# A change to a kernel

A Trainium2 kernel in Tile for eight cores. Each change is traced through the code before it is run; then its result is given, and at the end why.

## The inputs

From the reference program:

~~~python
D_MODEL = 1024
BATCH = 1
SEQ = 512
DEPTH = 2
CTX_LEN = 256
GRID_W = 64
RWKV_HEAD_DIM = 64
RWKV_DIM = D_MODEL
RWKV_HEADS = RWKV_DIM // RWKV_HEAD_DIM
DECAY_LORA = 64
ICLR_LORA = 64
GATE_LORA = 128
CONV_DIM = D_MODEL // 2
CONV_WIDTH = 31
SGU_DIM = D_MODEL // 2
SGU_GROUPS = 8
CHUNK = 128
D_FF = ((8 * D_MODEL // 3 + 255) // 256) * 256
N_BRANCH = 3
NORM_EPS = 1e-6
LN_EPS = 1e-5
GN_EPS = 64e-5
OFF_R = 0
OFF_K = OFF_R + RWKV_DIM
OFF_V = OFF_K + RWKV_DIM
OFF_WF = OFF_V + RWKV_DIM
OFF_WB = OFF_WF + DECAY_LORA
OFF_AF = OFF_WB + DECAY_LORA
OFF_AB = OFF_AF + ICLR_LORA
OFF_G = OFF_AB + ICLR_LORA
RWKV_COLS = OFF_G + GATE_LORA
OFF_CONV = RWKV_COLS
OFF_SGU = OFF_CONV + 2 * CONV_DIM
OFF_GATE = OFF_SGU + 2 * SGU_DIM
P_IN = OFF_GATE + N_BRANCH * D_MODEL
kernel_name = "hybrid_rwkv7_conformer_sgu_prefix_dit"
~~~

The reference program's inputs, by name, type and shape, before any split over the cores:

~~~text
x: bfloat16 [1, 512, 1024]
c: bfloat16 [1, 1024]
ctx: bfloat16 [1, 256, 1024]
c_ctx: bfloat16 [1024]
w_mod: bfloat16 [2, 1024, 6144]
b_mod: bfloat16 [2, 6144]
norm1_g: bfloat16 [2, 1024]
norm2_g: bfloat16 [2, 1024]
w_in: bfloat16 [2, 1024, 8576]
rwkv_shift: bfloat16 [2, 3, 3456]
rwkv_w0: bfloat16 [2, 2, 1024]
rwkv_w_up: bfloat16 [2, 2, 64, 1024]
rwkv_a0: bfloat16 [2, 2, 1024]
rwkv_a_up: bfloat16 [2, 2, 64, 1024]
rwkv_g_up: bfloat16 [2, 128, 1024]
rwkv_k_k: bfloat16 [2, 1024]
rwkv_k_a: bfloat16 [2, 1024]
rwkv_r_k: bfloat16 [2, 1024]
rwkv_gn_g: bfloat16 [2, 1024]
rwkv_gn_b: bfloat16 [2, 1024]
rwkv_out: bfloat16 [2, 1024, 1024]
conv_dw: bfloat16 [2, 31, 512]
conv_dw_b: bfloat16 [2, 512]
conv_ln_g: bfloat16 [2, 512]
conv_ln_b: bfloat16 [2, 512]
conv_out: bfloat16 [2, 512, 1024]
sgu_ln_g: bfloat16 [2, 512]
sgu_ln_b: bfloat16 [2, 512]
sgu_w: bfloat16 [2, 8, 128, 128]
sgu_b: bfloat16 [2, 8, 128]
sgu_out: bfloat16 [2, 512, 1024]
w_merge: bfloat16 [2, 1024, 1024]
ffn_w_in: bfloat16 [2, 1024, 5632]
ffn_w_out: bfloat16 [2, 2816, 1024]
final_norm_g: bfloat16 [1024]
~~~

## The kernel

This version passes the check below. Parts that the changes do not touch are left out, as marked.

~~~python
import ml_dtypes
import numpy as np
import concourse.bass as bass
from concourse import mybir
from concourse.masks import make_identity
AF = mybir.ActivationFunctionType
OP = mybir.AluOpType
F32 = mybir.dt.float32
BF = mybir.dt.bfloat16
I32 = mybir.dt.int32
ds = bass.ds
ALL = ("core_a", "core_b", "hbm")
GROUPS = [list(range(8))]
E05 = 0.6065306597126334
def input_shard_spec():
    return {
        "x": (None, ALL, None),
        "ctx": (None, ALL, None),
        "rwkv_w0": (None, None, ALL),
        "rwkv_w_up": (None, None, None, ALL),
        "rwkv_a0": (None, None, ALL),
        "rwkv_a_up": (None, None, None, ALL),
# ... lines 23 to 35 left out
def _dbg(name, ap):
    pass
def kernel(tc, ins, outs):
# ... lines 39 to 41 left out
    V, A, G, PE, SP = nc.vector, nc.scalar, nc.gpsimd, nc.tensor, nc.sync
    from contextlib import ExitStack
    es = ExitStack()
    with es:
# ... lines 46 to 51 left out
        def ps(tag, shape, dt=F32):
            return pp.tile(shape, dt, name="ps_" + tag, tag=tag)
        nosync = mybir.DependencyInfo(mybir.DependencyClass.NoSync, mybir.DependencyReason.DATA)
        def mmg(mms):
            first = None
            for o, lh, rh in mms:
                i = PE.matmul(o, lhsT=lh, rhs=rh, start=first is None, stop=True, skip_group_check=True)
                if first is None:
                    first = i
                else:
                    tc.add_manual_dep(i.ins, first.ins.name, nosync, reason="bank clear first")
            return i
        epst = cp.tile([128, 1], F32, name="epst")
        V.memset(epst[:], 64e-5)
        HC = 64.0 / 9
        def inv_sqrt(o, x):
            oi, xi = o.bitcast(I32), x.bitcast(I32)
            w = rp.tile([128, 96], F32, name="nw")[0:o.shape[0], 0:o.shape[1]]
            V.tensor_scalar(oi, xi, 1, None, OP.arith_shift_right)
            yield V.tensor_scalar(oi, oi, -1.0, 1597463007.0, OP.mult, OP.add)
            yield V.tensor_tensor(w, o, o, OP.mult)
            yield V.tensor_tensor(w, w, x, OP.mult)
            yield V.scalar_tensor_tensor(w, w, -10.0 / 3, w, OP.add, OP.mult)
            yield V.scalar_tensor_tensor(o, w, 5.0, o, OP.add, OP.mult)
        def newton(o, x):
            for _ in inv_sqrt(o, x):
                pass
        def rsq(o, i, e):
            x = rp.tile([128, 96], F32, name="nx")[0:o.shape[0], 0:o.shape[1]]
            V.tensor_scalar(x, i, e, HC, OP.add, OP.mult)
            newton(o, x)
        sync = mybir.DependencyInfo(mybir.DependencyClass.Sync, mybir.DependencyReason.DATA)
        def after(dmas, ins):
            for q in dmas:
                tc.add_manual_dep(q.ins, ins.ins.name, sync, reason="keep bulk loads off the exchanges")
        warm = cp.tile([128, 1], F32, name="warm")
        def preload(f, ins):
            with tc.issue_after(ins.ins):
                act(warm[:], epst[:], f)
        def keep_warm(n, ins, cols=512):
            t = ps("mm", [128, 512])
            first = None
            for _ in range(n):
                x_ = PE.matmul(t[:, 0:cols], lhsT=ones[:], rhs=smask[:].rearrange("p c t -> p (c t)")[:, 0:cols], start=True, stop=True)
                if first is None:
                    first = x_
                    after([x_], ins)
                else:
                    tc.add_manual_dep(x_.ins, first.ins.name, nosync, reason="in one run")
        def pad2(t):
            return t.rearrange("p h (a f) -> p (h a) f", a=2)[:, 0:4:3, :]
        def act(o, i, f, **k):
            return A.activation(o, i, f, **k)
        def collective(out_ap, in_ap, **pat):
            with tc.collective(replica_groups=GROUPS, shared_outs=[out_ap], sems=1) as cc:
                (recv,) = cc.sems
                inc = cc.remote_dma_broadcast_einops(out_ap, in_ap, remote_sem=recv, **pat)
                cc.wait_inc(recv, 16, acquire=[out_ap])
        def gather_h(o, i):
            cut = [(o[:, :, h * 4:h * 4 + 4, :].rearrange("p r k t -> p r (k t)"), i[:, h * 4:h * 4 + 4, :].rearrange("p k t -> p (k t)")) for h in range(2)]
            with tc.collective(replica_groups=GROUPS, shared_outs=[x[0] for x in cut], sems=2) as cc:
                for (d_, s_), sem in zip(cut, cc.sems):
                    cc.remote_dma_broadcast_einops(d_, s_, remote_sem=sem, repeat="R p f -> S p R f")
                for (d_, s_), sem in zip(cut, cc.sems):
                    cc.wait_inc(sem, 16, acquire=[d_])
        xin = ap.tile([96, 1024], BF, name="xin", tag="R1")
        SP.dma_start(out=xin[0:32, :], in_=ins["ctx"][0, :, :])
        SP.dma_start(out=xin[32:96, :], in_=ins["x"][0, :, :])
        crow = cp.tile([16, 128], BF, name="crow")
        SP.dma_start(out=crow[0:8, :], in_=ins["c"][0, :].rearrange("(k p) -> k p", p=128))
        SP.dma_start(out=crow[8:16, :], in_=ins["c_ctx"][:].rearrange("(k p) -> k p", p=128))
        wm = [wp.tile([128, 8, 6, 128], BF, name=f"wm{l}", tag=f"X{l}") for l in range(2)]
        def load_mod(l, j):
            return SP.dma_start(out=wm[l][:, :, j, :], in_=ins["w_mod"][l].rearrange("(k p) c -> p k c", p=128)[:, :, ds(j * 1024 + pid * 128, 128)])
        load_mod(0, 1)
        load_mod(0, 0)
        def load_layer(l, behind=None):
            W, q = {}, []
            src = ins["w_in"][l].rearrange("(k p) c -> p k c", p=128)
            t = wp.tile([128, 8, 816], BF, name=f"win{l}", tag="win")
# ... lines 132 to 141 left out
        def load_late(l, W):
            src, t, q = ins["w_in"][l].rearrange("(k p) c -> p k c", p=128), W["win"], []
            t2 = wp.tile([128, 8, 256], BF, name=f"wcs{l}", tag="wcs")
            for i, o in enumerate((3456, 4480, 3968, 4992)):
                q.append(SP.dma_start(out=t2[:, :, i * 64:(i + 1) * 64], in_=src[:, :, ds(o + pid * 64, 64)]))
            W["wcs"] = t2
            if l == 0:
                after(q, h0i)
            else:
                load_gates(l, W)
        def load_gates(l, W):
            src, t = ins["w_in"][l].rearrange("(k p) c -> p k c", p=128), W["win"]
            return [SP.dma_start(out=t[:, :, 432 + i * 128:432 + (i + 1) * 128], in_=src[:, :, ds(5504 + i * 1024 + pid * 128, 128)]) for i in range(3)]
        def load_out(l, W):
            q = []
            t = wp.tile([128, 8, 1024], BF, name=f"wcso{l}", tag="X1")
            q.append(SP.dma_start(out=t[:, 0:4, :], in_=ins["conv_out"][l].rearrange("(r p) d -> p r d", p=128)))
            q.append(SP.dma_start(out=t[:, 4:8, :], in_=ins["sgu_out"][l].rearrange("(r p) d -> p r d", p=128)))
            W["cso"] = t
            t = wp.tile([128, 8, 1024], BF, name=f"wro{l}", tag="X0")
            q.append(SP.dma_start(out=t[:], in_=ins["rwkv_out"][l].rearrange("(r p) d -> p r d", p=128)))
            W["ro"] = t
            return q
        def load_merge(l, W):
            t = wp.tile([128, 8, 1024], BF, name=f"wmg{l}", tag="X2")
            SP.dma_start(out=t[:], in_=ins["w_merge"][l].rearrange("(r p) d -> p r d", p=128))
            W["mg"] = t
        def load_ffn_in(l, W):
            t = wp.tile([128, 8, 704], BF, name=f"wfi{l}", tag="win")
            src = ins["ffn_w_in"][l].rearrange("(k p) c -> p k c", p=128)
            W["fi"] = t
            return [SP.dma_start(out=t[:, :, 0:352], in_=src[:, :, ds(pid * 352, 352)]),
                    SP.dma_start(out=t[:, :, 352:704], in_=src[:, :, ds(2816 + pid * 352, 352)])]
        def load_ffn_out(l, W, i):
            src = ins["ffn_w_out"][l].rearrange("(r q) d -> q r d", q=352)
            W.setdefault("fo", {})
            n = min(128, 352 - i * 128)
            t = wp.tile([128, 8, 1024], BF, name=f"wfo{l}_{i}", tag=("X1", "X0", "X2")[i])
            W["fo"][i] = t
            return SP.dma_start(out=t[0:n, :, :], in_=src[i * 128:i * 128 + n, :, :])
        brow = cp.tile([12, 128], BF, name="brow")
        for l in range(2):
            A.dma_start(out=brow[l * 6:l * 6 + 6, :], in_=ins["b_mod"][l].rearrange("(j c) -> j c", j=6)[:, ds(pid * 128, 128)])
        idb = cp.tile([128, 128], BF, name="idb")
        make_identity(nc, idb[:])
        ones = cp.tile([128, 128], BF, name="ones")
        V.memset(ones[:], 1.0 / 1024)
        smask = cp.tile([128, 6, 129], BF, name="smask")
        V.memset(smask[:], 1.0)
        V.memset(smask[:, :, 0:1], 0.0)
        xT = ap.tile([128, 8, 96], F32, name="xT")
        for hf in range(2):
            t = ps("mm", [128, 4, 96], BF)
# ... lines 195 to 197 left out
        amod = cp.tile([128, 2, 2, 2, 8], F32, name="amod")
        hg = cp.tile([128, 2, 2, 8], F32, name="hg")
        def derive_amod(l, wh):
            for s in range(2):
                V.scalar_tensor_tensor(
                    amod[:, l, wh, s, :], modv(l, 1 + 3 * wh, s), 1.0,
                    pT[:, base["n1" if wh == 0 else "n2"] + l * 8:base["n1" if wh == 0 else "n2"] + l * 8 + 8],
                    OP.add, OP.mult)
        SL = ((0, 32, 1), (32, 96, 0))
        def rms_mod(dst, l, wh, final=False, plain=False, t0=0):
            n = 96 - t0
            sq = r1.tile([128, 8, 96], BF, name="sq", tag="ba")
            xa = r1.tile([128, 8, 96], F32, name="xa", tag="fa")
            t = ps("mm", [128, 96])
# ... lines 212 to 222 left out
            rstd = rp.tile([128, 96], F32, name="rstd", tag="rs")
# ... lines 224 to 238 left out
        csil = cp.tile([16, 128], BF, name="csil")
        preload(AF.Sigmoid, act(csil[:], crow[:], AF.Silu))
        t = ps("mm", [128, 16], BF)
        PE.transpose(t[:], csil[:], idb[0:16, 0:16])
        sc = cp.tile([128, 2, 8], BF, name="sc")
        V.tensor_copy(sc[:], t[:].rearrange("p (s k) -> p s k", s=2))
        def modulation(items, name):
            own = cp.tile([128, len(items), 2], F32, name="own" + name)
            full = cp.tile([128, 8, len(items), 2], F32, name="mod" + name)
            pm = ps("mm", [128, len(items), 2])
# ... lines 249 to 258 left out
        bT = cp.tile([128, 12], F32, name="bT")
        t = ps("mm", [128, 12], BF)
        PE.transpose(t[:], brow[:], idb[0:12, 0:12])
        V.tensor_copy(bT[:], t[:])
        def modv(l, j, s, k=slice(0, 8)):
            full, i = mods[(l, j)]
            return full[:, k, i, s]
        one1 = cp.tile([1, 128], BF, name="one1")
        V.memset(one1[:], 1.0)
        oi = list(modulation([(0, 0), (0, 1)], "a"))[-1]
        hown0 = ap.tile([128, 8, 96], BF, name="hown", tag="hown")
        h0i = rms_mod(hown0, 0, 0, plain=True)
        H0 = ap.tile([128, 8, 8, 96], BF, name="H", tag="H")
        gather_h(H0, hown0)
        prow = cp.tile([128, 128], BF, name="prow")
        crw = cp.tile([128, 128], BF, name="crw")
# ... lines 275 to 278 left out
        def prows(name, src, n):
            base[name] = pos[0]
            (A if name in ("n1", "sh_k", "w0", "a0") else SP).dma_start(out=prow[pos[0]:pos[0] + n, :], in_=src)
            pos[0] += n
# ... lines 283 to 303 left out
        srow = cp.tile([1, 2, 64 + 64 + 128], BF, name="srow")
# ... lines 305 to 307 left out
        sguw = cp.tile([128, 2, 128], BF, name="sguw")
        SP.dma_start(out=sguw[:], in_=ins["sgu_w"].rearrange("l g p q -> p (l g) q"))
        wup = cp.tile([128, 2, 128], BF, name="wup")
        SP.dma_start(out=wup[:], in_=ins["rwkv_w_up"].rearrange("l d k c -> (d k) l c"))
        aup = cp.tile([128, 2, 128], BF, name="aup")
        SP.dma_start(out=aup[:], in_=ins["rwkv_a_up"].rearrange("l d k c -> (d k) l c"))
        gup = cp.tile([128, 2, 128], BF, name="gup")
        SP.dma_start(out=gup[:], in_=ins["rwkv_g_up"].rearrange("l k c -> k l c"))
        ones512 = cp.tile([128, 128], BF, name="ones512")
        V.memset(ones512[:], 1.0 / 512)
        bo = cp.tile([128, 128], BF, name="bo")
        bo64 = cp.tile([128, 128], BF, name="bo64")
# ... lines 320 to 324 left out
        cen = cp.tile([128, 128], BF, name="cen")
# ... lines 326 to 341 left out
        gmask = cp.tile([128, 2, 512], BF, name="gmask")
        lmask = cp.tile([128, 7, 256], BF, name="lmask")
        pT = cp.tile([128, 128], F32, name="pT")
        t = ps("mm", [128, 128], BF)
# ... lines 346 to 348 left out
        def pc(name, i):
            return pT[:, base[name] + i:base[name] + i + 1]
        omka = cp.tile([128, 2], F32, name="omka")
        V.tensor_scalar(omka[:], pT[:, base["k_a"]:base["k_a"] + 2], -1.0, 1.0, OP.mult, OP.add)
        ork = cp.tile([128, 2, 128], BF, name="ork")
        for l in range(2):
            V.tensor_scalar(ork[:, l, :], bo[:], pc("r_k", l), None, OP.mult)
        cT = cp.tile([128, 96], F32, name="cT")
        idd = cp.tile([128, 64], BF, name="idd")
        dwd = cp.tile([128, 24, 64], BF, name="dwd")
        dwi = lambda l, j: j // 2 if l == 0 else 16 + (j - 8) // 2
        swT = cp.tile([128, 2, 128], BF, name="swT")
        lng = cp.tile([128, 2], F32, name="lng")
        sgb = cp.tile([128, 2, 128], F32, name="sgb")
        lbb = cp.tile([128, 2, 128], BF, name="lbb")
        def late_params():
            after([SP.dma_start(out=gmask[:], in_=nc.inline_tensor(gm.astype(ml_dtypes.bfloat16), name="gmaskc")[:]),
                   SP.dma_start(out=lmask[:], in_=nc.inline_tensor(lm.reshape(128, 7, 256).astype(ml_dtypes.bfloat16), name="lmaskc")[:])], hm)
            t = ps("mm", [128, 96], BF)
            PE.transpose(t[:], crw[0:96, :], idb[0:96, 0:96])
            V.tensor_copy(cT[:], t[:])
            V.tensor_tensor(idd[:], idb[:, 0:64], idb[:, 64:128], OP.add)
            for ll in range(2):
                for j in (range(0, 31, 2) if ll == 0 else range(8, 23, 2)):
                    G.tensor_scalar(dwd[:, dwi(ll, j), :], idd[:], cT[:, ll * 31 + j:ll * 31 + j + 1], 0.5, OP.mult, OP.mult)
# ... lines 374 to 376 left out
                t = ps("mm", [128, 128], BF)
                PE.transpose(t[:], sguw[:, ll, :], idb[:])
                A.copy(swT[:, ll, :], t[:])
                t = ps("mm", [128, 128])
                PE.matmul(t[:, 0:64], lhsT=one1[:], rhs=srow[:, ll, 0:64], start=True, stop=True)
                V.tensor_copy(lbb[:, ll, 64:128], t[:, 0:64])
                t = ps("mm", [128, 128])
                PE.matmul(t[:, 0:1], lhsT=srow[:, ll, 0:128], rhs=one1[:, 0:1], start=True, stop=True)
                V.tensor_copy(lng[:, ll:ll + 1], t[:, 0:1])
                t = ps("mm", [128, 128])
# ... lines 387 to 389 left out
        Wst = ap.tile([128, 2, 6, 128], BF, name="Wst")
        G.memset(Wst[:], 0.0)
        Vz = ap.tile([128, 6, 2, 128], BF, name="Vz")
        G.memset(Vz[:], 0.0)
        vbz = ap.tile([128, 6, 128], BF, name="vbz")
        G.memset(vbz[:], 0.0)
        Az = ap.tile([128, 3, 4, 128], BF, name="Az")
        G.memset(Az[:], 0.0)
        MVz = ap.tile([128, 3, 4, 128], BF, name="MVz")
        G.memset(MVz[:], 0.0)
        S1 = upadL = upadC = upadV = sbv = cs_u = None
        for l in range(2):
            last = l == 1
            W = W0 if l == 0 else load_layer(l)
            if l == 0:
                H = H0
# ... lines 406 to 414 left out
            else:
                hown = ap.tile([128, 8, 96], BF, name="hown", tag="hown")
                li = rms_mod(hown, l, 0)
                keep_warm(10, li)
                H = ap.tile([128, 8, 8, 96], BF, name="H", tag="H")
                gather_h(H, hown)
            _dbg(f"H{l}", H)
            projs, updma = [], None
            def proj(w, c0, m, seg, tag="mm"):
                n = 512 if seg == 1 else 256
                t = ps(tag, [m, 8, n // 8])
                a, b = (32, 96) if seg == 1 else (0, 32)
                for k in range(8):
                    pji = PE.matmul(t[:], lhsT=w[:, k, c0:c0 + m], rhs=H[:, :, k, a:b], start=(k == 0), stop=(k == 7))
                projs.append(pji)
                return t[:].rearrange("p r t -> p (r t)")
            load_late(l, W)
            win, wcs = W["win"], W["wcs"]
            SEG = ((0, 0, 256, 1), (1, 256, 768, 259))
            segs = (SEG[1],) if last else SEG
            la = 256 if last else 0
            def conv_sgu():
                nonlocal updma, S1, upadL, upadC, upadV, sbv, cs_u
                S1 = ap.tile([128, 4, 8, 96], BF, name="S1", tag="S1")
                upad = ap.tile([128, 1408], BF, name="upad", tag="upad")
                G.memset(upad[:], 0.0)
                upadL = upad[:, 0:752].rearrange("p (r t) -> p r t", r=8)
                upadC = upad[:, 752:752 + 286]
                upadV = upad[:].rearrange("p (r t) -> p r t", t=64)
                if last:
                    V.memset(S1[:, :, :, 0:32], 0.0)
                sbv = ap.tile([128, 768], BF, name="sbv", tag="sbv")
                cs_u = ap.tile([128, 768], BF, name="cs_u", tag="cs_u")
                for seg, a, b, o in segs:
                    n = b - a
                    ta = proj(wcs, 0, 128, seg, "g")
                    tb = proj(wcs, 128, 128, seg, "g")
                    act(sbv[0:64, a:b], tb[0:64, :], AF.Tanh, scale=0.5)
                    A.copy(sbv[64:128, a:b], tb[64:128, :])
                    V.tensor_copy(cs_u[64:128, a:b], ta[64:128, :])
                    sb = sbv[0:64, a:b]
                    if seg == 0:
                        V.scalar_tensor_tensor(upadC[0:64, 15:271], sb, 1.0, ta[0:64, :], OP.add, OP.mult)
                    elif l == 0:
                        V.scalar_tensor_tensor(upadL[0:64, :, 15:79], sb.rearrange("p (r t) -> p r t", r=8), 1.0, ta[0:64, :].rearrange("p (r t) -> p r t", r=8), OP.add, OP.mult)
                    else:
                        V.scalar_tensor_tensor(upadV[0:64, 7:15, :], sb.rearrange("p (r t) -> p r t", r=8), 1.0, ta[0:64, :].rearrange("p (r t) -> p r t", r=8), OP.add, OP.mult)
                    if seg == 0:
                        SP.dma_start(out=upad[64:128, 752:1037], in_=upad[0:64, 753:1038])
                    elif l == 0:
                        updma = SP.dma_start(out=upad[64:128, 0:751], in_=upad[0:64, 1:752])
                    else:
                        SP.dma_start(out=upad[64:128, 0:1344], in_=upad[0:64, 64:1408])
            zs = {}
            for nm in ("l", "k", "v", "r"):
                c0 = {"r": 0, "k": 128, "v": 256, "l": 384}[nm]
                m = 48 if nm == "l" else 128
                skip = last and nm == "r"
                zp = rp.tile([128, 772], BF, name="zp")
                for c in (0, 257, 258, 771):
                    V.memset(zp[0:m, c:c + 1], 0.0)
                z = ap.tile([128, 768], BF, name="z_" + nm)
                if skip:
                    G.memset(z[:, 0:256], 0.0)
                for seg, a, b, o in SEG:
                    if skip and seg == 0:
                        continue
                    t = proj(win, c0, m, seg)
                    A.copy(zp[0:m, o:o + b - a], t)
                    n = b - a
                    t1 = rp.tile([128, 512], BF, name="t1")
                    t2 = rp.tile([128, 512], BF, name="t2")
# ... lines 487 to 491 left out
                if nm == "l":
                    lo3 = ap.tile([128, 3, 768], BF, name="lo3")
# ... lines 494 to 505 left out
            th0 = lo3[:, 0, :]
            thi = act(th0, th0, AF.Tanh)
            if l == 0:
                after(load_gates(l, W), zk_i)
                after([load_mod(0, j) for j in range(2, 6)] + [load_mod(1, j) for j in range(6)], updma)
            sgs, avs = [], []
            for d in range(2):
                sg = r1.tile([128, 6, 129], F32, name="sg", tag="f" + "ac"[d])
                av = r1.tile([128, 768], BF, name="av", tag="b" + "ab"[d])
                V.memset(sg[:, :, 0:1], 0.0)
                for seg, a, b, o in SEG:
                    n = b - a
                    t = ps("x", [128, 512])
                    PE.matmul(t[:, 0:n], lhsT=wup[d * 64:(d + 1) * 64, l, :], rhs=th0[d * 64:(d + 1) * 64, a:b], start=True, stop=True)
                    act(sg[:, a // 128:b // 128, 1:129], t[:, 0:n].rearrange("p (c t) -> p c t", t=128), AF.Sigmoid, bias=pc("w0", l * 2 + d))
                    t = ps("x", [128, 512])
                    PE.matmul(t[:, 0:n], lhsT=aup[d * 64:(d + 1) * 64, l, :], rhs=lo3[d * 64:(d + 1) * 64, 1, a:b], start=True, stop=True)
                    lsig = act(av[:, a:b], t[:, 0:n], AF.Sigmoid, bias=pc("a0", l * 2 + d))
                sgs.append(sg)
                avs.append(av)
            gsig = lo3[:, 2, :]
            kx = ap.tile([128, 768], BF, name="kx", tag="kx")
            V.tensor_scalar(kx[:], zk[:], pc("k_k", l), None, OP.mult)
            ksq = r1.tile([128, 768], BF, name="ksq", tag="bc")
            act(ksq[:], kx[:], AF.Square)
            kk = ap.tile([128, 768], BF, name="kk", tag="kk")
            n12 = ps("x", [128, 6, 2])
            for c in range(6):
                PE.matmul(n12[:, c, :], lhsT=ksq[:, c * 128:(c + 1) * 128], rhs=bo[:, 0:128:64], start=True, stop=True)
            x12 = rp.tile([128, 12], F32, name="x12")
            V.tensor_scalar(x12[:], n12[:].rearrange("p c h -> p (c h)"), 1e-24, HC, OP.max, OP.mult)
            y12 = rp.tile([128, 12], F32, name="y12")
            newton(y12[:], x12[:])
            ye = r1.tile([128, 12, 64], BF, name="ye", tag="bd")
# ... lines 540 to 553 left out
            big = wp.tile([128, 8192], BF, name="big", tag="X2")
            c6 = lambda x: x.rearrange("p (c t) -> p c t", c=6)
            for d in range(2):
                sg, av = sgs[d], avs[d]
                cf = r1.tile([128, 6, 129], F32, name="cf", tag="f" + "bd"[d])
                V.tensor_tensor_scan(cf[:].rearrange("p c t -> p (c t)"), smask[:].rearrange("p c t -> p (c t)"), sg[:].rearrange("p c t -> p (c t)"), 0.0, OP.mult, OP.add)
                mid = rp.tile([128, 6], F32, name="mid")
                V.tensor_copy(mid[:], cf[:, :, 64])
                g0 = rp.tile([128, 6], F32, name="g0")
                V.tensor_tensor(g0[:], cf[:, :, 128], mid[:], OP.subtract)
                gl = rp.tile([128, 6], F32, name="gl")
# ... lines 565 to 572 left out
                gam = ap.tile([128, 6], F32, name=f"gam{d}")
                with tc.issue_after(lsig.ins):
                    act(gam[:], gl[:], AF.Exp, scale=-E05)
                V.tensor_tensor(cf[:], cf[:], mid[:].unsqueeze(2).to_broadcast([128, 6, 129]), OP.subtract)
                ex, inc = cf[:, :, 0:128], cf[:, :, 1:129]
                if d == 0:
                    ea = r1.tile([128, 6, 128], BF, name="ea", tag="bc")
                    eb = r1.tile([128, 6, 128], BF, name="eb", tag="bd")
                    er = r1.tile([128, 6, 128], BF, name="er", tag="be")
                else:
                    ea = rp.tile([128, 772], BF, name="zp")[:, 0:768].rearrange("p (c t) -> p c t", c=6)
                    eb = rp.tile([128, 772], BF, name="zp")[:, 0:768].rearrange("p (c t) -> p c t", c=6)
                    er = ap.tile([128, 8, 96], BF, name="er", tag="hown")[:].rearrange("p k t -> p (k t)").rearrange("p (c t) -> p c t", c=6)
                es_ = ExitStack()
                es_.enter_context(tc.issue_after(lsig.ins))
                if d == 0:
                    exps += [act(ea[:], ex, AF.Exp, scale=-E05), act(eb[:], inc, AF.Exp, scale=E05), act(er[:], inc, AF.Exp, scale=-E05)]
                else:
                    exps += [act(ea, inc, AF.Exp, scale=E05), act(eb, ex, AF.Exp, scale=-E05), act(er, ex, AF.Exp, scale=E05)]
                es_.close()
                AR = big[:, d * 1536:(d + 1) * 1536].rearrange("p (c a t) -> p c a t", c=6, a=2)
                BK = big[:, 3072 + d * 1536:3072 + (d + 1) * 1536].rearrange("p (a t) -> p a t", a=2)
# ... lines 595 to 597 left out
                kd = r1.tile([128, 768], BF, name="kd", tag="bf") if d == 0 else ap.tile([128, 768], BF, name="kd1", tag="z_l")
                E = G if d else V
# ... lines 600 to 602 left out
                V.tensor_tensor(av[:], av[:], kk[:], OP.mult)
                V.tensor_tensor(BK[:, 0, :], av[:], ebf, OP.mult)
                D.append((AR, BK, gam, order))
            def conv_taps():
                for seg, a, b, o in segs:
                    n = b - a
                    pcv = ps("p", [64, 8, n // 8])
                    taps = range(0, 31, 2) if not (last and seg == 1) else range(8, 23, 2)
                    for j in taps:
                        kp = 64 if j == taps[-1] else 128
                        if seg == 0:
                            rhs = upadC[0:kp, j:j + 256].rearrange("p (r t) -> p r t", r=8)
                        elif l == 0:
                            rhs = upadL[0:kp, :, j:j + 64]
                        else:
                            rhs = upadV[0:kp, j - 8:j, :]
                        cvi = PE.matmul(pcv[:], lhsT=dwd[0:kp, dwi(l, j), :], rhs=rhs, start=(j == taps[0]), stop=(j == taps[-1]))
                        if j == taps[-1]:
                            ta_, tb_ = (32, 96) if seg == 1 else (0, 32)
                            act(S1[0:64, 3, :, ta_:tb_], pcv[:], AF.Identity, bias=cT[0:64, 62 + l:63 + l])
            if l == 0:
                conv_taps()
            for seg, a, b, o in segs:
                ta_, tb_ = (32, 96) if seg == 1 else (0, 32)
                for j in range(3):
                    tg = proj(win, 432 + j * 128, 128, seg, "p")
                    act(S1[:, j, :, ta_:tb_], tg.rearrange("p (r t) -> p r t", r=8), AF.Tanh, scale=0.5)
            with ExitStack() as aft:
                for x_ in exps:
                    aft.enter_context(tc.issue_after(x_.ins))
                act(gsig[:, la:768], gsig[:, la:768], AF.Tanh, scale=0.5)
                G.tensor_scalar(gsig[:, la:768], gsig[:, la:768], 0.5, 0.5, OP.mult, OP.add)
                act(sbv[64:128, la:768], sbv[64:128, la:768], AF.Gelu_apprx_tanh)
                act(cs_u[64:128, la:768], cs_u[64:128, la:768], AF.Gelu_apprx_tanh)
            if last:
                conv_taps()
            tiles = list(range(2, 6)) if last else list(range(6))
            n0 = tiles[0]
            nt = 6 - n0
            st_own = ap.tile([128, 2, 6], F32, name="st_own")
            if last:
                V.memset(st_own[:, :, 0:2], 0.0)
            t = ps("mm", [128, 6, 64], BF)
            for n_ in tiles:
                PE.transpose(t[:, n_, :], sbv[64:128, n_ * 128:(n_ + 1) * 128], idb[64:128, 64:128])
            vg = ap.tile([128, 6, 64], F32, name="vg", tag="mT")
            vsq = r1.tile([128, 6, 64], F32, name="vsq", tag="fa")
            act(vsq[:, n0:6, :], t[:, n0:6, :], AF.Square)
            V.tensor_reduce(st_own[:, 0, n0:6], t[:, n0:6, :], mybir.AxisListType.X, OP.add)
            A.copy(vg[:, n0:6, :], t[:, n0:6, :])
            V.tensor_reduce(st_own[:, 1, n0:6], vsq[:, n0:6, :], mybir.AxisListType.X, OP.add)
            st_all = ap.tile([128, 8, 12], F32, name="st_all")
            collective(st_all[:], st_own[:].rearrange("p a b -> p (a b)"), repeat="R p f -> S p R f")
            if last:
                after(load_out(l, W), zfirst)
            else:
                mod_b = modulation([(0, j) for j in range(2, 6)] + [(1, j) for j in range(6)], "b")
            ut = ap.tile([128, 3, 4, 4, 128], BF, name="ut", tag="H")
            bk1 = ap.tile([128, 3, 2, 2, 128], BF, name="bk1", tag="ylo")
            def half(t2, par, lev):
                m = 1 << lev
                return t2.rearrange("p q (b a m) -> p q b a m", a=2, m=m)[:, :, :, par, :]
            def comp(t2, lev):
                return t2.rearrange("p q (b m) -> p q b m", m=1 << lev)
            def branch(hf, j, fn, nr=8):
                t = ps("mm", [128, 4, 96])
                for q in range(4):
                    for r in range(nr):
                        lh, rh = fn(r, (hf * 4 + q) * 128)
                        bri = PE.matmul(t[:, q, t0:96], lhsT=lh, rhs=rh, start=(r == 0), stop=(r == nr - 1))
                tm = rp.tile([128, 4, 96], F32, name="tm", tag="tm")
                V.scalar_tensor_tensor(tm[:, :, t0:96], R1[:, j, hf * 4:hf * 4 + 4, t0:96], 1.0, t[:, :, t0:96], OP.add, OP.mult)
                return tm[:, :, t0:96], bri
            def token_norm():
                n = 96 - t0
                cv = R1[0:64, 3, :, t0:96]
                pm_ = ps("mm", [128, 96])
                for r in range(8):
                    i_ = PE.matmul(pm_[:, t0:96], lhsT=ones512[0:64, :], rhs=cv[:, r, :], start=(r == 0), stop=(r == 7))
                yield [i_]
                cvc = r1.tile([128, 4, 96], F32, name="cvc", tag="fa")
                cvs = r1.tile([128, 4, 96], BF, name="cvs", tag="ba")
                for h in range(2):
                    hs = slice(h * 64, h * 64 + 64)
                    i_ = V.tensor_tensor(cvc[hs, :, t0:96], R1[0:64, 3, h:8:2, t0:96], pm_[hs, t0:96].unsqueeze(1).to_broadcast([64, 4, n]), OP.subtract)
                    G.tensor_copy(cact[hs, 4:8, t0:96], R1[64:128, 3, h:8:2, t0:96])
                yield [i_]
                cc_, cs_ = cvc[:, :, t0:96], cvs[:, :, t0:96]
                yield [act(cs_, cc_, AF.Square)]
                pv_ = ps("mm", [128, 96])
                for j in range(4):
                    i_ = PE.matmul(pv_[:, t0:96], lhsT=ones512[:], rhs=cvs[:, j, t0:96], start=(j == 0), stop=(j == 3))
                yield [i_]
                cl = rp.tile([128, 96], F32, name="cl", tag="rs")[:, t0:96]
                x = rp.tile([128, 96], F32, name="nx")[:, t0:96]
                yield [V.tensor_scalar(x, pv_[:, t0:96], 1e-5, HC, OP.add, OP.mult)]
                for i_ in inv_sqrt(cl, x):
                    yield [i_]
                yield [G.tensor_tensor(cc_, cc_, cl.unsqueeze(1).to_broadcast([128, 4, n]), OP.mult)]
                for j in range(4):
                    i_ = G.tensor_scalar(cvc[:, j, t0:96], cvc[:, j, t0:96], pc("clg", l * 4 + j), pc("clb", l * 4 + j), OP.mult, OP.add)
                yield [i_]
                yield [act(cs_, cc_, AF.Tanh)]
                yield [V.scalar_tensor_tensor(cact[:, 0:4, t0:96], cs_, 1.0, cc_, OP.add, OP.mult)]
                _dbg(f"cact{l}", cact)
            def gain_terms():
                for seg, a, b, o in segs:
                    n = b - a
                    m = ps("mm", [128, 512])
                    PE.matmul(m[:, 0:n], lhsT=gup[:, l, :], rhs=gsig[:, a:b], start=True, stop=True)
                    A.mul(P1[:, a:b], m[:, 0:n], pc("gn_g", l))
                    m2 = ps("mm", [128, 512])
                    PE.matmul(m2[:, 0:n], lhsT=ork[:, l, :], rhs=rk[:, a:b], start=True, stop=True)
                    bn = rp.tile([128, 512], BF, name="bn", tag="t2")
                    V.tensor_tensor(bn[:, 0:n], zv[:, a:b], m2[:, 0:n], OP.mult)
                    V.scalar_tensor_tensor(P2[:, a:b], bn[:, 0:n], pc("gn_b", l), m[:, 0:n], OP.add, OP.mult)
            def token_branches():
                for hf in range(2):
                    ks = slice(hf * 4, hf * 4 + 4)
                    tm, _ = branch(hf, 1, lambda r, d0: (W["cso"][:, r, d0:d0 + 128], cact[:, r, t0:96]), 4)
                    tm2, bri = branch(hf, 2, lambda r, d0: (W["cso"][:, 4 + r, d0:d0 + 128], cact[:, 4 + r, t0:96]), 4)
                    G.tensor_tensor(acc[:, ks, t0:96], tm, tm2, OP.add)
                return bri
            t0 = 32 if last else 0
            cact = r1.tile([128, 8, 96], BF, name="cact", tag="bb")
            rk = ap.tile([128, 768], BF, name="rk", tag="kx")
            G.tensor_tensor(rk[:], zr[:], zk[:], OP.mult)
            acc = r1.tile([128, 8, 96], F32, name="acc", tag="fd")
            P1 = ap.tile([128, 768], BF, name="P1", tag="kk")
            P2 = r1.tile([128, 768], BF, name="P2", tag="bf")
            ut2 = wp.tile([128, 3, 4, 4, 128], BF, name="ut2", tag="win")
            bk2 = wp.tile([128, 3, 2, 2, 128], BF, name="bk2", tag="wcs")
# ... lines 735 to 738 left out
            azs = [Az[:, u] for u in range(3)] + [az2[:, u] for u in range(3)]
            bks = [bk1[:, u] for u in range(3)] + [bk2[:, u] for u in range(3)]
            tts = []
            wt = ps("p", [128, 512])
            if last:
                keep_warm(6, exps[4])
            for i in range(6):
                tt = rp.tile([128, 1088], BF, name="tt", bufs=6)
                tts.append(tt)
# ... lines 748 to 750 left out
            def tokens(i, d):
                AR, BK, gam, order = D[d]
                c = order[i]
                cs = slice(c * 128, (c + 1) * 128)
                t = ps("x", [128, 3, 128], BF)
                PE.transpose(t[:, 0, :], AR[:, c, 0, :], idb[:])
                PE.transpose(t[:, 1, :], BK[:, 0, cs], idb[:])
                PE.transpose(t[:, 2, :], BK[:, 1, cs], idb[:])
                A.mul(pad2(azs[i][:, d * 2:d * 2 + 2, :]), t[:, 0, :].rearrange("p (h f) -> p h f", h=2), -1.0)
                A.copy(bks[i][:, d, :, :], t[:, 1:3, :])
            pairs = [(i, d) for i in range(6) for d in range(2)]
            for n_, (i, d) in enumerate(pairs):
# ... lines 763 to 765 left out
                for h in range(2):
# ... lines 767 to 769 left out
                    gi = mmg([(g[:, 0:256], BK[hs, 0, cs], rhs), (g[:, 256:512], BK[hs, 1, cs], rhs)])
                    wc = 256 if n_ < 7 else 448
                    with tc.issue_after(gi.ins):
                        PE.matmul(wt[:, 0:wc], lhsT=ones[:], rhs=gmask[:, 0, 0:wc], start=True, stop=True)
                    V.tensor_tensor(uts[i][:, d * 2 + h, :, :].rearrange("p a t -> p (a t)"), g[:], gmask[:, d, :], OP.mult)
                if n_ >= 2:
                    tokens(*pairs[n_ - 2])
            for i, d in pairs[-2:]:
                tokens(i, d)
            st = ap.tile([128, 2, 6], F32, name="st")
            V.tensor_reduce(st[:].rearrange("p c n -> p (c n)"), st_all[:].rearrange("p r f -> p f r"), mybir.AxisListType.X, OP.add)
            mu = ap.tile([128, 6], F32, name="mu")
            V.tensor_scalar(mu[:], st[:, 0, :], 1.0 / 512, None, OP.mult)
            mu2 = ap.tile([128, 6], F32, name="mu2")
            V.scalar_tensor_tensor(mu2[:], mu[:], HC, mu[:], OP.mult, OP.mult)
            var = ap.tile([128, 6], F32, name="var")
            V.scalar_tensor_tensor(var[:], st[:, 1, :], HC / 512, mu2[:], OP.mult, OP.subtract)
            V.tensor_scalar(var[:], var[:], 0.0, 1e-5 * HC, OP.max, OP.add)
            rs6 = ap.tile([128, 6], F32, name="rs6")
# ... lines 789 to 791 left out
            for na, nb in (((2, 6),) if last else ((2, 6), (0, 2))):
                k = nb - na
                t = ps("mm", [128, 4, 128])
                for n_ in range(na, nb):
                    PE.matmul(t[:, n_ - na, :], lhsT=vbz[:, n_, :], rhs=swT[:, l, :], start=True, stop=True)
                w = rp.tile([128, 512], BF, name="sgw", tag="t1")
                V.scalar_tensor_tensor(w[64:128, 0:k * 128].rearrange("p (n t) -> p n t", n=k), t[64:128, 0:k, :], lng[64:128, l:l + 1],
                                       sgb[64:128, l:l + 1, :].to_broadcast([64, k, 128]), OP.mult, OP.add)
                rr, ta_, tb_ = (8, 32, 96) if na else (8, 0, 32)
                V.tensor_tensor(S1[64:128, 3, :, ta_:tb_], w[64:128, 0:k * 128].rearrange("p (r t) -> p r t", r=8),
                                cs_u[64:128, na * 128:nb * 128].rearrange("p (r t) -> p r t", r=8), OP.mult)
            _dbg(f"S1{l}", S1)
            R1 = ap.tile([128, 4, 8, 96], BF, name="R1", tag="R1")
            collective(R1[:].rearrange("p j r t -> p j (r t)"), S1[:].rearrange("p j r t -> p j (r t)"), rearrange="R p j (S t) -> S p j (R t)")
            def tq(tt, par):
                return tt[:, par * 512:par * 512 + 512].rearrange("p (q t) -> p q t", q=4)
            def skew(t2, w, lev):
                m = 1 << lev
                x = t2[:, 0:2 * (w + m)].rearrange("p (d x) -> p d x", d=2)[:, :, 0:w]
                return x.rearrange("p d (e a m) -> p d e a m", a=2, m=m)[:, :, :, 0, :]
            xqs, xbs = {}, {}
            def lev_x(lev, i):
                m = 1 << lev
                tt, uti = tts[i], uts[i]
                if i < 3:
                    xb = rp.tile([128, 640], BF, name="xb", bufs=5)
# ... lines 818 to 825 left out
            def lev_p(lev, i):
                m = 1 << lev
                tt, xq = tts[i], xqs.pop((lev, i))
                T = [tq(tt, par) for par in range(2)]
                p = ps(("p", "g")[i % 2], [128, 2, 4, 64])
                mms = []
                for par in range(2):
                    for q in range(4):
                        d = q // 2
                        o = comp(p[:, par, :, :], lev)[:, q]
                        if d == par:
                            mms.append((o, T[1 - d][:, q], half(xq[:, q:q + 1], d, lev)[:, 0]))
                        elif lev < 6:
                            mms.append((o, xq[:, q], half(T[par][:, q:q + 1], par, lev)[:, 0]))
                mmg(mms)
# ... lines 841 to 849 left out
            def pinned():
                st_ = ExitStack()
                for x_ in pins.values():
                    st_.enter_context(tc.issue_after(x_.ins))
                return st_
            def stage():
                with pinned():
                    got = next(stages, ())
                for x_ in got:
                    pins[x_.ins.engine] = x_
                return got
            for n_, (lev, i) in enumerate(steps):
# ... lines 862 to 868 left out
                with pinned():
                    if n_ + 2 < len(steps):
                        lev_x(*steps[n_ + 2])
                    llev = lev_p(lev, i)
                if l == 0 and 1 <= n_ <= 11:
                    next(mod_b)
                if i < 5:
                    continue
                if lev == 1 and l == 0:
                    next(mod_b, None)
                    load_out(l, W)
                    for l_, wh_ in ((0, 1), (1, 0), (1, 1)):
# ... lines 881 to 884 left out
            while stage():
                pass
            preload(AF.Ln, llev)
            S2 = ap.tile([128, 8, 96], BF, name="S2", tag="sbv")
            if last:
                V.memset(S2[:, :, 0:32], 0.0)
            yb = r1.tile([128, 768], BF, name="yb", tag="bc")
            ysq = r1.tile([128, 768], BF, name="ysq", tag="bd")
            rv = r1.tile([128, 768], F32, name="rv", tag="fb")
            yn = r1.tile([128, 768], BF, name="yn", tag="be")
            rb = yb
            def y_part(cl):
# ... lines 897 to 904 left out
                m = ps("x", [128, 2, 128])
                PE.matmul(m[:], lhsT=cen[:], rhs=c6(yb[:])[:, cl, :], start=True, stop=True)
                act(c6(ysq[:])[:, cl, :], m[:], AF.Square)
                V.tensor_tensor(c6(yn[:])[:, cl, :], m[:], c6(P1[:])[:, cl, :], OP.mult)
                m2 = ps("x", [128, 2, 128])
                PE.matmul(m2[:], lhsT=bo64[:], rhs=c6(ysq[:])[:, cl, :], start=True, stop=True)
                return act(c6(rv[:])[:, cl, :], m2[:], AF.Ln, bias=epst[:, 0:1])
            tbi = token_branches()
            load_ffn_out(l, W, 0)
# ... lines 914 to 916 left out
            for i in range(6):
                tt = tts[i]
                for d in range(2):
# ... lines 920 to 933 left out
                    ez = rp.tile([128, 384], BF, name="ez", bufs=3)
# ... lines 935 to 972 left out
            R2 = ap.tile([128, 8, 96], BF, name="R2", tag="cs_u")
            collective(R2[:].rearrange("p r t -> p (r t)"), S2[:].rearrange("p r t -> p (r t)"), rearrange="R p (S t) -> S p (R t)")
            mT = ap.tile([128, 8, 96], BF, name="mT", tag="mT")
# ... lines 976 to 981 left out
            def residual(wfn, gate):
                for hf in range(2):
                    t = wfn(hf)
                    for a, b, s in SL:
                        if a < t0:
                            continue
                        tm = rp.tile([128, 4, 64], F32, name="tmr", tag="tm")
                        V.tensor_tensor(tm[:, :, 0:b - a], t[:, :, a:b], gate(s)[:, hf * 4:hf * 4 + 4].unsqueeze(2).to_broadcast([128, 4, b - a]), OP.mult)
                        V.tensor_tensor(xT[:, hf * 4:hf * 4 + 4, a:b], xT[:, hf * 4:hf * 4 + 4, a:b], tm[:, :, 0:b - a], OP.add)
            def f_merge(hf):
                t = ps("mm", [128, 4, 96])
                for q in range(4):
                    for r in range(8):
                        PE.matmul(t[:, q, t0:96], lhsT=W["mg"][:, r, (hf * 4 + q) * 128:(hf * 4 + q + 1) * 128], rhs=mT[:, r, t0:96], start=(r == 0), stop=(r == 7))
                return t
            residual(f_merge, lambda s: hg[:, l, s, :])
            _dbg(f"xm{l}", xT)
            h2 = ap.tile([128, 8, 96], BF, name="h2", tag="hown")
# ... lines 1000 to 1003 left out
            H2 = ap.tile([128, 8, 8, 96], BF, name="H2", tag="H")
            gather_h(H2, h2)
            H = H2
            wfi = W["fi"]
            hid = ap.tile([128, 3, 8, 96], BF, name="hid", tag="S1")
            hr = ap.tile([128, 3, 8, 96], BF, name="hr", tag="R1")
# ... lines 1010 to 1012 left out
            for i in range(3):
                m = min(128, 352 - i * 128)
                for seg, a, b, o in segs:
# ... lines 1016 to 1020 left out
                    sg = rp.tile([128, 512], BF, name="sg", tag="tm")
# ... lines 1022 to 1028 left out
            for i in range(3):
                m = min(128, 352 - i * 128)
                for hf in range(2):
                    for q in range(4):
                        d0 = (hf * 4 + q) * 128
                        for r in range(8):
# ... lines 1035 to 1038 left out
                            elif i == 0:
                                tc.add_manual_dep(x_.ins, first.ins.name, nosync, reason="bank clear first")
            residual(lambda hf: tf[hf], lambda s: modv(l, 5, s))
            _dbg(f"xf{l}", xT)
        fT = ap.tile([128, 8, 96], BF, name="fT", tag="hown")
        rms_mod(fT, 0, 0, final=True, t0=32)
        fo = ap.tile([64, 8, 128], BF, name="fo", tag="mT")
        every = wp.tile([64, 2, 8, 512], BF, name="every", tag="X0")
        ov = out[0, :, :].rearrange("(r p) d -> p r d", r=8)
        for hf in range(2):
            t = ps("mm", [64, 4, 128], BF)
# ... lines 1050 to 1055 left out
~~~

## The check

Each version is built for the chip and then run in the instruction-level simulator with its race detector on. The run must end, and the outputs must be finite and agree with the reference within bounds. A version can fail by a data race, a semaphore race, a deadlock, NaN or inf, wrong values, a read of memory that it has not written, or a refusal by the build. The simulator fills memory that was never written with NaN and refuses most reads of bytes that still belong to an earlier tile. Tile gives a tile its slot at its first write; tiles of one tag take their slots in the order in which the code first writes them, while other ready work may be reordered; a deadlock over slots is found when the kernel is built.

## Change 1, to the kernel above

~~~diff
--- before.py
+++ after.py
@@ -603,29 +603,31 @@
                 V.tensor_tensor(av[:], av[:], kk[:], OP.mult)
                 V.tensor_tensor(BK[:, 0, :], av[:], ebf, OP.mult)
                 D.append((AR, BK, gam, order))
-            def conv_taps():
-                for seg, a, b, o in segs:
-                    n = b - a
-                    pcv = ps("p", [64, 8, n // 8])
-                    taps = range(0, 31, 2) if not (last and seg == 1) else range(8, 23, 2)
-                    for j in taps:
-                        kp = 64 if j == taps[-1] else 128
-                        if seg == 0:
-                            rhs = upadC[0:kp, j:j + 256].rearrange("p (r t) -> p r t", r=8)
-                        elif l == 0:
-                            rhs = upadL[0:kp, :, j:j + 64]
-                        else:
-                            rhs = upadV[0:kp, j - 8:j, :]
-                        cvi = PE.matmul(pcv[:], lhsT=dwd[0:kp, dwi(l, j), :], rhs=rhs, start=(j == taps[0]), stop=(j == taps[-1]))
-                        if j == taps[-1]:
-                            ta_, tb_ = (32, 96) if seg == 1 else (0, 32)
-                            act(S1[0:64, 3, :, ta_:tb_], pcv[:], AF.Identity, bias=cT[0:64, 62 + l:63 + l])
+            def conv_taps(seg, a, b):
+                pcv = ps("p", [64, 8, (b - a) // 8])
+                taps = range(0, 31, 2) if not (last and seg == 1) else range(8, 23, 2)
+                for j in taps:
+                    kp = 64 if j == taps[-1] else 128
+                    if seg == 0:
+                        rhs = upadC[0:kp, j:j + 256].rearrange("p (r t) -> p r t", r=8)
+                    elif l == 0:
+                        rhs = upadL[0:kp, :, j:j + 64]
+                    else:
+                        rhs = upadV[0:kp, j - 8:j, :]
+                    cvi = PE.matmul(pcv[:], lhsT=dwd[0:kp, dwi(l, j), :], rhs=rhs, start=(j == taps[0]), stop=(j == taps[-1]))
+                    if j == taps[-1]:
+                        ta_, tb_ = (32, 96) if seg == 1 else (0, 32)
+                        act(S1[0:64, 3, :, ta_:tb_], pcv[:], AF.Identity, bias=cT[0:64, 62 + l:63 + l])
+                    yield True
+            convs = [conv_taps(*sg_[:3]) for sg_ in segs]
             if l == 0:
-                conv_taps()
+                for q, n in ((0, 2), (1, 6)):
+                    for _ in range(n):
+                        next(convs[q])
             for seg, a, b, o in segs:
                 ta_, tb_ = (32, 96) if seg == 1 else (0, 32)
                 for j in range(3):
-                    tg = proj(win, 432 + j * 128, 128, seg, "p")
+                    tg = proj(win, 432 + j * 128, 128, seg, ("p" if last else ("g", "mm", "p")[j]))
                     act(S1[:, j, :, ta_:tb_], tg.rearrange("p (r t) -> p r t", r=8), AF.Tanh, scale=0.5)
             with ExitStack() as aft:
                 for x_ in exps:
@@ -635,7 +637,8 @@
                 act(sbv[64:128, la:768], sbv[64:128, la:768], AF.Gelu_apprx_tanh)
                 act(cs_u[64:128, la:768], cs_u[64:128, la:768], AF.Gelu_apprx_tanh)
             if last:
-                conv_taps()
+                for _ in convs[0]:
+                    pass
             tiles = list(range(2, 6)) if last else list(range(6))
             n0 = tiles[0]
             nt = 6 - n0
@@ -739,8 +742,8 @@
             azs = [Az[:, u] for u in range(3)] + [az2[:, u] for u in range(3)]
             bks = [bk1[:, u] for u in range(3)] + [bk2[:, u] for u in range(3)]
             tts = []
-            wt = ps("p", [128, 512])
             if last:
+                wt = ps("p", [128, 512])
                 keep_warm(6, exps[4])
             for i in range(6):
                 tt = rp.tile([128, 1088], BF, name="tt", bufs=6)
@@ -770,12 +773,18 @@
                     gi = mmg([(g[:, 0:256], BK[hs, 0, cs], rhs), (g[:, 256:512], BK[hs, 1, cs], rhs)])
                     wc = 256 if n_ < 7 else 448
                     with tc.issue_after(gi.ins):
-                        PE.matmul(wt[:, 0:wc], lhsT=ones[:], rhs=gmask[:, 0, 0:wc], start=True, stop=True)
+                        if last:
+                            PE.matmul(wt[:, 0:wc], lhsT=ones[:], rhs=gmask[:, 0, 0:wc], start=True, stop=True)
+                        elif not next(convs[0], False):
+                            next(convs[1])
                     V.tensor_tensor(uts[i][:, d * 2 + h, :, :].rearrange("p a t -> p (a t)"), g[:], gmask[:, d, :], OP.mult)
                 if n_ >= 2:
                     tokens(*pairs[n_ - 2])
             for i, d in pairs[-2:]:
                 tokens(i, d)
+            for q in convs:
+                for _ in q:
+                    pass
             st = ap.tile([128, 2, 6], F32, name="st")
             V.tensor_reduce(st[:].rearrange("p c n -> p (c n)"), st_all[:].rearrange("p r f -> p f r"), mybir.AxisListType.X, OP.add)
             mu = ap.tile([128, 6], F32, name="mu")
~~~

### Trace

1. The hunks, in order.
- Hunk 1: `conv_taps` becomes a generator over one segment that yields after each tap. `convs` holds one generator per segment. For `l == 0`, 2 taps of segment 0 and 6 taps of segment 1 are traced at once. The buffers are PSUM tag `p`, `dwd`, `upad`, `cT` and `S1[0:64, 3]`.
- Hunk 1, gates: `tg` takes tags `g`, `mm`, `p` for j = 0, 1, 2 in layer 0, and still `p` in the last layer.
- Hunk 2: the last layer drains `convs[0]` where it called `conv_taps()`.
- Hunk 3: `wt` (tag `p`) is made only if `last`.
- Hunk 4: in layer 0 the filler matmul is replaced by one conv tap per head, under `tc.issue_after(gi.ins)`.
- Hunk 5: after the last `tokens`, the generators are drained.

2. Tap counts in layer 0. `segs = SEG`, so `convs` has two generators, each over `range(0, 31, 2)`, which is 16 taps. The early code takes 2 and 6, leaving 14 and 10, or 24. The pair loop has 12 pairs times 2 heads, also 24. Heads 0 to 13 advance `convs[0]`. At head 14, `next(convs[0], False)` gives False and `next(convs[1])` runs, up to head 23. The tap j = 30 runs its `act` before its `yield True`, so both evacuations are traced by head 23. No StopIteration is raised, and the drain finds nothing left.

3. Names and late binding. `sg_[:3]` gives (seg, a, b), and these are now parameters, so later reuse of `a`, `b`, `seg` does no harm. `l`, `last` and `upadL` are read from the enclosing scope, and every tap is consumed in the same layer. The loop `for q in convs: for _ in q` only rebinds loop names. In the last layer `segs` holds one entry, and `convs[0]` is segment 1, drained before the branch statistics. `wt` is used only under `if last`. All names resolve.

4. Accumulation interleaved with other groups: do other matmuls with `start=True` clear the conv bits? `pcv` segment 0 is [64, 8, 32] and segment 1 is [64, 8, 64], at most 512 fp32, one bank each. PSUM tiles are padded to a bank, so `gi`, transposes and projections clear other banks. The Trainium skill says `first_mm` clears only the bank holding its output. Each conv has `start` at tap 0 and its taps follow through one PSUM tile, so no sum is lost here.

5. How many slots has tag `p`? The pool line is among lines 46 to 51, left out. The printed helper is `return pp.tile(shape, dt, name="ps_" + tag, tag=tag)`, with no per-tag `bufs`. Every tag made through it therefore takes the pool's count. The printed tags are `mm`, `x`, `g` and `p`. The Trainium skill gives PSUM 8 banks per partition, and each tile takes at least one, so four tags of equal count allow at most 2 each.

6. First writes on tag `p` in layer 0 up to the pair loop, in order: `pcv` seg 0 (early taps), `pcv` seg 1 (early taps), `tg` seg 0 j = 2, `tg` seg 1 j = 2. With two slots, the first two fill the tag. `tg` seg 0 j = 2 can be written only when one `pcv` is released. `pcv` seg 0 is released after its final `act(S1[0:64, 3, ...], pcv[:], AF.Identity, ...)`, which needs tap 16, traced at head 13 of the pair loop. `pcv` seg 1 is released only after head 23.

7. That is a wait of earlier code on later code. Can the scheduler simply run heads 0 to 13 first? The conv tap of head k follows its `gi` by `issue_after`, so 14 `gi` groups must be issued. Each `gi` writes a PSUM tile `g` of 512 fp32, a whole bank (its tag is on a left-out line). It is read by `V.tensor_tensor(uts[i][:, d * 2 + h, :, :]..., g[:], gmask[:, d, :], OP.mult)`, and the bank is free only after that read. So the question becomes whether the write into `uts[i]` can happen.

8. Destination of head 0. `ut = ap.tile([128, 3, 4, 4, 128], BF, name="ut", tag="H")`, where three of the six `uts` entries come from `ut` and the rest from `ut2`, tag `win`; the list itself is left out, but by the pattern of `azs` and `bks` the first three are `ut`. Tag `H` was last held by `H0`, 8·8·96·2 = 12288 bytes per partition, and `ut` is 3·4·4·128·2 = 12288 bytes, the same region reused. `H0` is still needed by `proj`: `rhs=H[:, :, k, a:b]`, including both `tg` with j = 2. The bufs of `ap` is not printed. Hand-managed pairs such as `rk` on tag `kx`, `P1` on `kk` and `ut` on `H` are the pattern of a one-slot pool.

9. Follow the circle with one slot for `H`:
- `ut`'s first write (head 0, Vector) waits for the release of `H0`.
- The release of `H0` waits for the matmuls of `tg` j = 2, both segments.
- Those wait for a slot of tag `p`, held by the two `pcv`.
- The earlier `pcv` waits for its 16th tap, behind `gi` of head 13.
- `gi` of head 13 waits for a bank freed by a Vector read that writes `ut`.

Even if `g` could use every bank other than the two held ones, at most 6 heads could issue, and 14 are needed. Reordering does not open this circle.

10. Did the old code have it? There `conv_taps()` traced all taps and both evacuations before the gates, so each `pcv` was released independently of `ut`. `wt` came after the gates, and its matmuls had no gate reader behind them. The circle is new. With three `p` slots it would not exist, since the gate tiles could rotate through the third; step 5 excludes that for equal counts.

11. Would two `H` slots change it? Then heads 0 to 11 run into `ut`. Head 12 is the first to write `ut2` on tag `win`, needing `win` released by the same gates, yet `gi` of heads 12 and 13 could issue if two `g` banks are free. In that case the circle opens. The finding thus rests on the single slot of `ap`.

12. Remaining places. The gate tiles j = 0 and j = 1 on `g` and `mm` are evacuated by their own `act` with no later dependency. `S1[0:64, 3]` is now written later, but its reader, the `R1` collective, is traced after the drain, so it is ordered by tracked dependencies. `pcv` operands are unchanged: `dwd` and `upad` in SBUF, output in PSUM. `upad` is not overwritten before head 23 in the printed lines. The last layer keeps the old order.

13. Weighing. Values, bounds and operands hold up. The fault met first is the slot circle between tags `p` and `H` in layer 0. It is independent of schedule and would be found while the kernel is built. The unprinted pool counts are the only uncertainty. The forecast is a deadlock.

Verdict before the run: it deadlocks (chance of passing: 14 in 100).

### Result

The version deadlocked.

~~~text
concourse.bass_interp.DeadlockException: Deadlock detected!
Tile xb_1267 (needed by I-1268, InstTensorCopy from kernel.py::827) is waiting for a slot of tag 'xb' (without tag= or offset=, a tile's tag is its name) of pool 'rot' (bufs=5); all of that tag's slots are held by xb_1106, xb_1114, xb_1122, xb_1215, xb_1241.
Tile upad_3144 (needed by I-3145, InstMemset from kernel.py::440) is waiting for a slot of tag 'upad' (without tag= or offset=, a tile's tag is its name) of pool 'acts' (bufs=1); all of that tag's slots are held by upad_528.
Tile hid_2644 (needed by I-2646, InstMemset from kernel.py::1019) is waiting for a slot of tag 'S1' of pool 'acts' (bufs=1); all of that tag's slots are held by S1_527.
Tile ps_p_784 (needed by I-785, InstMatmult from kernel.py::428) is waiting for a slot of tag 'p' of pool 'ps' (bufs=2); all of that tag's slots are held by ps_p_754, ps_p_757.
Tile ut_847 (needed by I-874, InstTensorTensor from kernel.py::780) is waiting for a slot of tag 'H' of pool 'acts' (bufs=1); all of that tag's slots are held by H_225.
Tile ps_g_880 (needed by I-881, InstMatmult from kernel.py::58) is waiting for a slot of tag 'g' of pool 'ps' (bufs=2); all of that tag's slots are held by ps_g_870, ps_g_875.
Tile zp_3172 (needed by I-3173, InstMemset from kernel.py::475) is waiting for a slot of tag 'zp' (without tag= or offset=, a tile's tag is its name) of pool 'rot' (bufs=2); all of that tag's slots are held by zp_3066, zp_3107.
Tile wmg0_2397 (needed by I-2398, InstDMACopy from kernel.py::167) is waiting for a slot of tag 'X2' of pool 'weights' (bufs=1); all of that tag's slots are held by big_699.
Tile tt_3452 (needed by I-3453, InstDMACopy from kernel.py::751) is waiting for a slot of tag 'tt' (without tag= or offset=, a tile's tag is its name) of pool 'rot' (bufs=6); all of that tag's slots are held by tt_858, tt_860, tt_862, tt_864, tt_866, tt_868.
[cut]
~~~

## Trying a fix

Steps 6 to 9 found this fault: ps_p_784 is the third "p" tile, a gate with j = 2, waiting behind ps_p_754 and ps_p_757, the two pcv. H_225 therefore blocks ut_847, and ps_g_870 and ps_g_875 block ps_g_880. The gate needs another tag.

~~~diff
--- before.py
+++ after.py
@@ -628,5 +628,5 @@
                 ta_, tb_ = (32, 96) if seg == 1 else (0, 32)
                 for j in range(3):
-                    tg = proj(win, 432 + j * 128, 128, seg, ("p" if last else ("g", "mm", "p")[j]))
+                    tg = proj(win, 432 + j * 128, 128, seg, ("p" if last else ("g", "mm", "g")[j]))
                     act(S1[:, j, :, ta_:tb_], tg.rearrange("p (r t) -> p r t", r=8), AF.Tanh, scale=0.5)
             with ExitStack() as aft:
~~~

Layer 0 gates now use only "g" and "mm", and each tile is released by its own Tanh, which needs no head. H_225 can then be released, ut_847 written and the heads advance the taps. No PSUM tile is added. The two pcv still fill tag "p" until heads 13 and 23; a left-out user of that tag before then would close another circle, but the printed ones come later. The remaining risk is a fault that the build stop hid. Chance of passing: 88 in 100.

The patched version passed the check.

The run confirms that the circle is gone for the check; the patched version was not run on a chip. The patch cures the fault and keeps both splits of the taps. It gives up the gates' third tag in layer 0: j = 2 now shares "g" with j = 0 and with the heads. Tag "x", whose printed tiles have readers of their own, is an untested alternative. "would close another circle" is too strong: a left-out user of "p" closes one only if a head waits on it.

## Why change 1 failed

The rule that decides the case is Tile's: a tile takes its slot at its first write, and the slot comes free only after the tile's last access. An accumulation that stays open holds its slot until its last tap has run and its result has been read. Before the change, in layer 0, `conv_taps()` traced both segments in full, evacuations included, ahead of the gates, so the gates on `p` waited only for work that no head held back.

On a chip. The build stops while the instructions are being ordered, so no program exists and nothing reaches a chip.

The trace in hindsight. The forecast was right, by the right cause, and the patched version's pass bears it out. Steps 6 to 9 decided it. Step 1 names a fifth hunk, but the diff has four: the filler and the drain are in one. This changes nothing in the argument. Step 5 argued at most two slots per PSUM tag from the 8 banks, and the message confirms bufs=2 for `p` and `g`. Step 8 guessed one slot for `H` from reuse patterns because the pool line is left out; the message confirms bufs=1. Step 7 left the tag of `g` open; it is `g`, so only two heads get a bank, tighter than the bound of 6 in step 9. The two-slot case for `H` in step 11 was not run. Step 13 calls the pool counts the only uncertainty, but step 8 had also guessed from a pattern which `uts` entries lie in `ut`; the message names `ut_847` as the waiting tile.

To carry over. When an accumulation is split so that its tile stays open across later code, list every tile of the same tag first written before its release. Where the open tiles leave no slot for one of them, follow whether the last tap or the read after it waits, directly or through other tags' slots, on that first write or on work that depends on it.
